# A change to a kernel

A Trainium2 kernel in raw Bass. Each change is traced through the code before it is run; then its result is given, and at the end why.

## The inputs

From the reference program:

~~~python
D_MODEL = 1024
BATCH = 1
SEQ = 512
DEPTH = 1
CHUNK = 64
Q_BLOCK = 128
POOL_WIDTH = D_MODEL // 2
POOL_WINDOWS = (2, 4, 8, 16)
N_POOL_GROUPS = len(POOL_WINDOWS)
POOL_GROUP = POOL_WIDTH // N_POOL_GROUPS
SB_HEAD_DIM = 64
SB_HEADS = (D_MODEL // 2) // SB_HEAD_DIM
SB_WIDTH = SB_HEADS * SB_HEAD_DIM
IN_WIDTH = POOL_WIDTH + 3 * SB_WIDTH
N_BRANCHES = 2
D_FF = 4 * D_MODEL
RMS_EPS = 1e-6
DEPTH_2 = 2
MIX_WIDTH = D_MODEL
MLA_HEADS = 8
MLA_NOPE_DIM = 64
MLA_ROPE_DIM = 32
MLA_V_DIM = 64
MLA_Q_LORA = 384
MLA_KV_LORA = 256
MLA_WIDTH = MLA_HEADS * MLA_V_DIM
ROPE_THETA = 10000.0
CONV_CH = MIX_WIDTH - MLA_WIDTH
CONV_GROUPS = 8
CONV_K = 31
IN_COLS = MLA_Q_LORA + MLA_KV_LORA + MLA_ROPE_DIM + 2 * CONV_CH
D_FF_2 = 2816
FFN_CONV_K = 3
EPS = 1e-6
_drawn_inputs = setup_inputs
def setup_inputs(seed=0):
    out = dict(first_inputs(seed))
    for name, value in second_inputs(seed + 1).items():
        if name != "x":
            out[name + "_2"] = value
    return out
def setup_inputs(seed=0):
    import zlib
    import numpy as np
    out = dict(_drawn_inputs(seed))
    spreads = {}
    factors = {'g_pre_mix': 2.958,
     'pool_scale': 4.649,
     'b_gate': 8.0,
     'g_post_mix': 3.762,
     'g_pre_mlp': 4.089,
     'g_post_mlp': 4.772,
     'g_mix_2': 8.0,
     'g_q_2': 8.0,
     'g_kv_2': 8.0,
     'b_dw_conv_2': 7.993,
     'g_conv_ln_2': 32.679,
     'b_conv_ln_2': 29.356,
     'g_ffn_2': 7.875,
     'b_dw_ffn_2': 8.0,
     'g_final_2': 7.784}
    for name, (base, spread) in spreads.items():
        noise = np.random.default_rng([zlib.crc32(name.encode()), seed]).standard_normal(out[name].shape)
        drawn = base * np.exp(spread * noise) if base else spread * noise
        out[name] = __import__('jax').numpy.asarray(drawn.astype(out[name].dtype))
    for name, factor in factors.items():
        out[name] = (out[name] * factor).astype(out[name].dtype)
    return out
~~~

## The kernel

This version passes the check below. Parts that the changes do not touch are left out, as marked.

~~~python
from contextlib import ExitStack
import concourse.bass as bass
from concourse import mybir
P = 128
D = 1024
S = 512
KT = D // P
HALF_TILES = KT // 2
TT = S // P
EPS = 1e-6
SLOTS = 4
CW = 512
HALF = D // 2
HT = HALF // P
# ... lines 15 to 31 left out
QL, KVL, RD = 384, 256, 32
QT, KVT = QL // P, KVL // P
ND = 64
# ... lines 35 to 55 left out
C_PRE, C_PSC, C_BG, C_POST, C_PMLP, C_QMLP = 0, 8, 12, 28, 36, 44
N_ROWS1 = 52
L_MIX, L_GQ, L_GKV, L_BDW, L_GLN, L_BLN, L_FFN, L_BFF = 0, 8, 11, 13, 17, 21, 25, 33
# ... lines 59 to 67 left out
N_OUT = N_PB1 + HT
N_UP = N_OUT + 2 * KT
N_DOWN = N_UP + F1G * KT
N_END1 = N_DOWN + 2 * F1T
M_A = 0
# ... lines 73 to 92 left out
def ended_in(g):
    done = range(len(FILL)) if g >= STEPS else range(fill_from(g + 1) // 4)
    return [FILL[p] + (2 * (p % 2),) for p in done if 4 * p + 4 > fill_from(min(g, STEPS))]
def first_chunk(l):
    return N_END1 + l * M_END
COUNTS = {
    "w_round": (N_END1, M_END), "w_split": (N_END1, M_END), "w_used": (N_END1, M_END),
    "sq_ready": (3 * KT, 2 * KT + QT + KVT + HT), "sq_added": (3 * (KT - 1), 2 * KT + QT + KVT + HT - 5),
    "stat_ready": (3, 5), "var_ready": (3, 5), "ln_ready": (3, 5), "guess_ready": (3, 5), "newton": (6, 10),
    "rstd_ready": (3, 5), "x_new": (0, 2 * KT), "xg_round": (KT, 2 * KT), "xg_ready": (KT, 2 * KT),
    "a_ready": (F1T, F2T), "as_round": (F1T, F2T), "as_ready": (F1T, F2T), "o_round": (HT, HT), "o_split": (HT, HT),
    "proj_out": (0, 8 + 1), "eps_made": (0, 1), "cn_ready": (0, KVT), "kr_step": (0, 4), "kr_round": (0, 1),
    "kr_ready": (0, 1), "kr_copied": (0, 8), "trig_made": (0, 1), "trig_turned": (0, 2), "glu_sig": (0, 4), "u_ready": (0, 4), "pad_zero": (0, 2), "lat_round": (0, QT + KVT),
    "lat_ready": (0, QT + KVT), "q_made": (0, 2 * PAIRS), "qk_round": (0, 4 * PAIRS), "qk_ready": (0, 4 * PAIRS),
    "s_ready": (0, BLOCKS), "mx_step": (0, BLOCKS), "p_exp": (0, BLOCKS), "p_step": (0, BLOCKS),
# ... lines 108 to 114 left out
def before(l):
    return {name: first + l * each for name, (first, each) in COUNTS.items()}
# ... lines 117 to 138 left out
def two_blocks(nc, x, g_pre_mix, w_in, w_pool_mix, pool_scale, w_br_pool, w_br_sb, w_gate, b_gate,
# ... lines 140 to 142 left out
    with ExitStack() as ctx:
# ... lines 144 to 166 left out
        x_t = sb("x_t", [P, KT, S])
# ... lines 168 to 174 left out
        arena = sb("arena", [P, 32, S])
# ... lines 176 to 178 left out
        ones = sb("ones", [P, P])
        tri = sb("tri", [P, 2, P], F32R)
        cols1 = sb("cols1", [P, N_ROWS1])
        cols_all = sb("cols_all", [P, DEPTH2, N_COLS2])
# ... lines 183 to 187 left out
        sq = sb("sq", [P, 4, S])
        tri_f = sq[:, 3, 0:2 * P].rearrange("p (a n) -> p a n", a=2)
        ssum = sb("ssum", [P, S])
# ... lines 191 to 193 left out
        rstd = sb("rstd", [P, 2, S])
# ... lines 195 to 201 left out
        rows1 = arena[0:N_ROWS1, 14, 0:P]
        rows2 = ssum[0:N_ROWS2, 0:DEPTH2 * P].rearrange("p (l n) -> p l n", l=DEPTH2)
        rows_tap = [rs0[:, 0:P], rs1[:, 0:P]]
        rows_turn = [rs0[:, P:2 * P], rs1[:, P:2 * P]]
        rows_ftap = [r[0:2 * F2T, 0:3 * P].rearrange("p (k n) -> p k n", k=3) for r in (var, rstd[:, 0, :])]
        arena_flat = arena[:, :, :].rearrange("p a n -> p (a n)")
        u_pad = arena_flat[:, 0:HT * (LEFT + S)].rearrange("p (g n) -> p g n", g=HT)
        gates = arena[:, 5:21, :]
        o_f = arena[:, 21:25, :]
        la = arena[:, 25:27, :]
        sp = arena[:, 27:29, :]
        at = arena[:, 29:31, :]
        sq_flat = sq[:, :, :].rearrange("p a n -> p (a n)")
# ... lines 215 to 217 left out
        t_sb = arena[:, 21:25, :]
        t_pb = arena[:, 25:27, :]
        merged = arena[:, 27:29, :]
        mixg = arena[:, 0:8, :]
# ... lines 222 to 227 stand in the diff
        l_lo = split_flat[:, 6 * S + 2 * L_ALL:6 * S + 4 * L_ALL].rearrange("p (h n) -> p h n", h=2)
        at_hi, at_lo = split[:, 17:19, :], split[:, 19:21, :]
        v_f = arena[:, 31, :]
# ... lines 231 to 233 left out
        ckv_f = arena[:, 23:25, :]
        epsv = arena[:, 3, :]
        af = arena[:, 5:9, :]
        gf = arena[:, 9:13, :]
# ... lines 238 to 241 left out
        stacks = [arena_flat[:, first:first + 4 * STACK].rearrange("p (c n) -> p c n", c=4) for first in (18 * S, 9 * S)]
        diag = arena_flat[:, 30 * S:32 * S].rearrange("p (r n) -> p r n", r=GROUPS)
        vv = arena_flat[:, 5 * S:9 * S].rearrange("p (k i n) -> p k i n", k=TT, i=PAIRS)
        prob = arena[:, 23:27, :]
        qf = arena[:, 27:29, :]
        krf = arena[:, 0, :]
# ... lines 248 to 264 left out
        bank_a = ctx.enter_context(nc.psum_tensor("bank_a", [P, 4, S], F32))
        bank_b = ctx.enter_context(nc.psum_tensor("bank_b", [P, 4, S], F32))
        sets = (bank_a, bank_b)
# ... lines 268 to 309 left out
        sq_ready = sem("sq_ready")
        sq_added = sem("sq_added")
        stat_ready = sem("stat_ready")
# ... lines 313 to 354 left out
        mix_out = sem("mix_out")
        xinc_ready = sem("xinc_ready")
# ... lines 357 to 415 left out
        def _(sp_):
# ... lines 417 to 477 left out
            for l in range(DEPTH2):
# ... lines 479 to 491 left out
                for k in range(KT):
                    n = M_KV + k
                    slot = slot_of(n)
# ... lines 495 to 516 left out
                for i in range(PAIRS):
# ... lines 518 to 520 left out
                    slot = slot_of(n)[:, 0:2 * P].rearrange("p (k h c) -> p k h c", k=KVT, h=2)
# ... lines 522 to 525 left out
                    for k in range(QT):
                        n = M_PAIR + i * SLOTS + 1 + k
                        slot = slot_of(n)[:, 0:2 * P]
# ... lines 529 to 549 left out
            sp_.dma_start(gain_fin, g_final.rearrange("(a d) -> a d", a=1).broadcast_to((P, D))).then_inc(gain_land, 16)
# ... lines 551 to 557 left out
        def _(pool):
# ... lines 559 to 579 left out
            def add_squares(count, before_sq, before_add, before_stat):
                for t in range(1, count):
                    pool.wait_ge(sq_ready, before_sq + t + 1)
                    if t == 1 and before_stat:
                        pool.wait_ge(stat_ready, before_stat)
                    if t > 1:
                        pool.wait_ge(sq_added, before_add + t - 1)
                    nc.gpsimd.tensor_tensor(ssum[:, :], sq[:, 0, :] if t == 1 else ssum[:, :], sq[:, t % 4, :],
                                            ALU.add).then_inc(sq_added, 1)
# ... lines 589 to 594 left out
            def pool_group(g):
# ... lines 596 to 601 left out
                src, d, turn = u_pad[:, g, :], 1, 0
                while d < w:
                    lo = LEFT - (w - 2 * d)
                    dst = wsum[:, turn % 2, :]
                    pstep(nc.gpsimd.tensor_tensor(dst[:, lo:LEFT + S], src[:, lo:LEFT + S], src[:, lo - d:LEFT + S - d],
                                                  ALU.add))
                    src, d, turn = dst, 2 * d, turn + 1
                pstep(nc.gpsimd.tensor_tensor(head16[:, 0:w], src[:, LEFT:LEFT + w], consts[:, 4:4 + w], ALU.mult))
                pstep(nc.gpsimd.tensor_tensor(pooled[:, g, 0:w], head16[:, 0:w], pooled[:, g, 0:w], ALU.subtract))
                dst = wsum[:, turn % 2, LEFT + w:LEFT + S]
                pstep(nc.gpsimd.tensor_scalar(dst, src[:, LEFT + w:LEFT + S], 1.0 / w, None, ALU.mult))
                nc.gpsimd.tensor_tensor(pooled[:, g, w:S], dst, pooled[:, g, w:S], ALU.subtract).then_inc(pool_ready, 1)
                pool.wait_ge(pool_ready, g + 1)
            pool.wait_ge(pos_land, 32)
            pool.wait_ge(pool_step, 1)
# ... lines 617 to 627 stand in the diff
                            pool.wait_ge(diag_used, was[diag_used.name] + (j - 1) * GROUPS + r + 1)
                        c = L_TAP + r * (HALF // LANES) + j * SHIFTS
                        taps = cols_all[:, l, c:c + SHIFTS].unsqueeze(2).broadcast_to((P, SHIFTS, LANES))
# ... lines 631 to 634 left out
                add_squares(KVT, sq0 + KT, added0 + KT - 1, was["stat_ready"] + 1)
                add_squares(QT, sq0 + KT + KVT, added0 + KT + KVT - 2, was["stat_ready"] + 2)
# ... lines 637 to 639 left out
                pool.wait_ge(stat_ready, was["stat_ready"] + 4)
                add_squares(KT, sq0 + KT + KVT + QT + HT, added0 + KT + KVT + QT + HT - 4, was["stat_ready"] + 4)
        @block.scalar
        def _(act):
            def split1(n, i=0, per=0):
                s = n % SLOTS
                act.wait_ge(w_land[s], i * (16 * per // SLOTS) + landed1(n))
                if n >= SLOTS:
                    act.wait_ge(w_used, i * per + (n - SLOTS + 1))
                nc.scalar.activation(w_hi[:, s, :], w_raw[:, s, :], ACT.Copy).then_inc(w_round, 1)
# ... lines 650 to 654 left out
            def square(src, t, before_sq, before_add):
                if t >= 4:
                    act.wait_ge(sq_added, before_add + max(t - 4, 1))
                nc.scalar.activation(sq[:, t % 4, :], src, ACT.Square).then_inc(sq_ready, 1)
# ... lines 659 to 670 left out
            def input_squares(t):
                act.wait_ge(x_land[t], 16)
                nc.scalar.activation(x_norm[:, t, :, :], x_in[t], ACT.Square, accum_out=tok[:, 0, t:t + 1]).then_inc(tok_sq, 1)
# ... lines 674 to 686 left out
            for f in range(5, KT):
                nc.scalar.activation(x_t[:, f, :], bank_a[:, f - 4, :], ACT.Copy).then_inc(xt_out, 1)
            def input_hi(f, banks):
                nc.scalar.activation(h_hi[:, f, :], banks[:, f % 4, :], ACT.Copy,
                                     scale=cols1[:, C_PRE + f:C_PRE + f + 1]).then_inc(h_round, 1)
# ... lines 692 to 702 left out
            def put_out(kind, i, b):
# ... lines 704 to 708 left out
                else:
                    for j in range(2):
                        t = 2 * i + j
                        nc.scalar.activation(gates[:, t, :], bank_b[:, b + j, :], ACT.Identity,
                                             bias=cols1[:, C_BG + t:C_BG + t + 1]).then_inc(gate_out, 1)
# ... lines 714 to 790 left out
            for g in range(HT):
                nc.scalar.activation(h_hi[:, HT + g, :], bank_b[:, g, :], ACT.Copy,
                                     scale=cols1[:, C_PSC + g:C_PSC + g + 1]).then_inc(y_round, 1)
            sigmoid_gates(2)
            for k in range(HT):
                split1(N_PB0 + k)
# ... lines 797 to 805 left out
            for k in range(HT):
                split1(N_SB1 + k)
            merge_hi(0)
            for k in range(HT):
                split1(N_PB1 + k)
            for k in range(HT):
                split1(N_OUT + k)
            act.wait_ge(w_used, N_PB1 + HT)
            merge_hi(1)
# ... lines 815 to 820 stand in the diff
                        act.wait_ge(post_made, 3 * number + f - 3)
                    else:
                        act.wait_ge(w_used, last_chunk + 1)
                    square(sets[f // 4][:, f % 4, :], f, before_sq, before_add)
            def post_guess(number):
                act.wait_ge(stat_ready, number)
                if number == 1:
                    act.wait_ge(eps_set, 1)
                nc.scalar.activation(rs0[:, :], bank_a[:, 0, :], ACT.Ln, scale=1.0 / D, bias=eps_col[:, :]).then_inc(ln_ready, 1)
                act.wait_ge(ln_ready, number)
                nc.scalar.activation(rs1[:, :], rs0[:, :], ACT.Exp, scale=-0.5).then_inc(guess_ready, 1)
            post_squares(range(4), 0, N_OUT + KT - 1, 0, 0)
            for k in range(N_OUT + KT + SLOTS, N_UP + 2):
                split1(k)
            post_squares(range(4, KT), 0, N_UP - 1, 0, 0)
            split1(N_UP + 2)
            post_guess(1)
            split1(N_UP + 3)
            for f in range(KT):
# ... lines 840 to 848 stand in the diff
                for j in range(4):
                    t = 4 * g + j
                    if t >= 4:
                        act.wait_ge(a_ready, i * (4 * gper) + (t - 3))
                    nc.scalar.activation(relu[:, j, :], set_[:, j, :], ACT.Relu).then_inc(relu_out, 1)
                split1(N_UP + SLOTS + (1 + g) * KT, i, gper * KT)
                for j in range(4):
                    t = 4 * g + j
                    act.wait_ge(relu_out, i * (4 * gper) + (t + 1))
                    nc.scalar.activation(relu[:, j, :], relu[:, j, :], ACT.Square).then_inc(relu_sq, 1)
                for k in range(1, 4):
                    split1(N_UP + SLOTS + (1 + g) * KT + k, i, gper * KT)
            for k in range(4, KT):
                split1(N_UP + SLOTS + k)
            rsqrt_guess(2)
            up1_out(0)
            with act.Fori(0, F1G // 2 - 1) as i:
                for g in range(1, 3):
                    for k in range(4, KT):
                        split1(N_UP + SLOTS + g * KT + k, i, 2 * KT)
                    up1_out(g, i, 2)
            def act_split(acts, k, first=0, i=0):
                act.wait_ge(a_ready, i * 4 + (first + k + 1))
# ... lines 872 to 874 left out
            for k in range(4, KT):
                split1(N_UP + SLOTS + (F1G - 1) * KT + k)
            up1_out(F1G - 1)
            def act_pair(split_, acts, n, k, first=0, i=0):
                for two in range(2):
                    split_(n + 2 * two, i, 8)
                    split_(n + 2 * two + 1, i, 8)
                    act_split(acts, k + two, first, i)
            with act.Fori(0, F1T // 4 - 1) as i:
                for two in range(2):
                    act_pair(split1, act1, N_DOWN + 8 + 4 * two, 4 + 2 * two, 0, i)
            def split_layer(l, n, i=0, per=0):
                s, c = (first_chunk(l) + n) % SLOTS, width2(n)
                act.wait_ge(w_land[s], i * (16 * pieces2(n) * per // SLOTS) + landed2(l, n))
# ... lines 889 to 899 stand in the diff
                sq0, added0, norm0 = was["sq_ready"], was["sq_added"], was["var_ready"]
                def split2(n, i=0, per=0):
                    split_layer(l, n, i, per)
                for f in range(KT):
                    if l == 0:
                        act.wait_ge(x_new1, KT + f + 1)
                    else:
# ... lines 907 to 914 stand in the diff
                rsqrt_guess(norm0 + 1)
                for k in range(KT):
                    split2(M_G + SLOTS + k)
# ... lines 918 to 921 left out
                for k in range(4, KT):
                    split2(M_KV + k)
                for k in range(4):
                    split2(M_Q + k)
                for t in range(KVT):
                    square(bank_a[:, t, :], t, sq0 + KT, added0 + KT - 1)
                split2(M_Q + 4)
                act.wait_ge(kr_step, was[kr_step.name] + 4)
                nc.scalar.activation(kr_hi[ND:P, :], rot[ND:P, 0, :], ACT.Copy).then_inc(kr_round, 1)
                split2(M_Q + 5)
                rsqrt_guess(norm0 + 2)
                split2(M_Q + 6)
                split2(M_Q + 7)
                for t in range(KVT):
                    act.wait_ge(cn_ready, was[cn_ready.name] + t + 1)
                    nc.scalar.activation(lat_hi[:, QT + t, :], ckv_f[:, t, :], ACT.Copy).then_inc(lat_round, 1)
# ... lines 938 to 954 left out
                def base(j):
                    act.wait_ge(diag_used, was[diag_used.name] + (j + 1) * GROUPS)
                    nc.scalar.activation(conv[:, j, :], conv_banks[j], ACT.Identity,
                                         bias=cols_all[:, l, L_BDW + j:L_BDW + j + 1]).then_inc(conv_ready, 1)
                act.wait_ge(w_used, was[w_used.name] + M_Q + KT)
                for t in range(QT):
                    nc.scalar.activation(lat_hi[:, t, :], bank_b[:, t, :], ACT.Copy,
                                         scale=cols_all[:, l, L_GQ + t:L_GQ + t + 1]).then_inc(lat_round, 1)
                split2(M_PAIR + 1)
                act.wait_ge(sq_added, added0 + KT - 1 + KVT - 1)
# ... lines 965 to 1040 left out
                for j in range(HT):
                    act.wait_ge(ln_out, was[ln_out.name] + j + 1)
                    nc.scalar.activation(un[:, j, :], conv[:, j, :], ACT.Silu, scale=cols_all[:, l, L_GLN + j:L_GLN + j + 1],
                                         bias=cols_all[:, l, L_BLN + j:L_BLN + j + 1]).then_inc(silu_ready, 1)
# ... lines 1045 to 1050 left out
                def input_hi(turn):
                    f = UP_ORDER[turn]
                    act.wait_ge(x_new, was["x_new"] + turn + 1)
                    nc.scalar.activation(h_hi[:, f, :], x_t[:, f, :], ACT.Copy,
                                         scale=cols_all[:, l, L_FFN + f:L_FFN + f + 1]).then_inc(xg_round, 1)
# ... lines 1056 to 1069 left out
                def mid_and_silu(g, i=0, gper=0):
                    if g:
                        act.wait_ge(a_ready, was[a_ready.name] + i * (2 * gper) + 2 * g)
                    for j in range(4):
                        tile = i * (2 * gper) + (2 * g + j % 2 + F2T * (j // 2))
                        act.wait_ge(z_out, was[z_out.name] + i * (4 * gper) + (4 * g + j + 1))
                        nc.scalar.activation(cz[:, j, :], zp[:, j, 1:1 + S], ACT.Identity,
                                             scale=cols_all[:, l, bass.ds(tile + (L_FTAP + 2 * F2T), 1)],
                                             bias=cols_all[:, l, bass.ds(tile + L_BFF, 1)]).then_inc(z_mid, 1)
# ... lines 1079 to 1124 left out
        def _(dve):
            def tt(out_, a, b, op):
                return nc.vector.tensor_tensor(out_, a, b, op)
            def stt(out_, a, s, b, op0, op1):
                return nc.vector.scalar_tensor_tensor(out=out_, in0=a, scalar=s, in1=b, op0=op0, op1=op1)
            def rest(out_, full, hi):
                return tt(out_, full, hi.bitcast(F32), ALU.subtract)
            def split_lo(n, c=CW, i=0, per=0):
                s = n % SLOTS
                dve.wait_ge(w_round, i * per + (n + 1))
                rest(w_lo[:, s, 0:c], w_raw[:, s, 0:c], w_hi[:, s, 0:c]).then_inc(w_split, 1)
            def rstd_of(number, bank, slot, width=D, beside=None):
                if beside is not None:
                    beside()
                    dve.wait_ge(ln_ready, number)
                dve.wait_ge(stat_ready, number)
                nc.vector.tensor_scalar(var[:, :], bank, 1.0 / width, EPS, ALU.mult, ALU.add).then_inc(var_ready, 1)
                dve.wait_ge(guess_ready, number)
                tt(rs0[:, :], rs1[:, :], rs1[:, :], ALU.mult).then_inc(newton, 1)
                dve.wait_ge(newton, 2 * number - 1)
                stt(rs0[:, :], rs0[:, :], -0.5, var[:, :], ALU.mult, ALU.mult).then_inc(newton, 1)
                dve.wait_ge(newton, 2 * number)
                stt(rstd[:, slot, :], rs0[:, :], 1.5, rs1[:, :], ALU.add, ALU.mult).then_inc(rstd_ready, 1)
            def rstd_into(number, bank, width, beside=None):
                dve.wait_ge(stat_ready, number)
                nc.vector.tensor_scalar(var[:, :], bank, 1.0 / width, EPS, ALU.mult, ALU.add).then_inc(var_ready, 1)
                if beside is not None:
                    beside()
                dve.wait_ge(guess_ready, number)
                tt(rs0[:, :], rs1[:, :], rs1[:, :], ALU.mult).then_inc(newton, 1)
                dve.wait_ge(newton, 2 * number - 1)
                stt(rs0[:, :], rs0[:, :], -0.5, var[:, :], ALU.mult, ALU.mult).then_inc(newton, 1)
# ... lines 1157 to 1171 stand in the diff
                nc.vector.tensor_scalar(tok[:, 2, c], tok[:, 2, c], 1.0 / D, EPS, ALU.mult, ALU.add).then_inc(tok_step, 1)
            def tokens_rstd(number, c):
                dve.wait_ge(tok_guess, 2 * number + 2)
                tt(tok[:, 5, c], tok[:, 4, c], tok[:, 4, c], ALU.mult).then_inc(tok_step, 1)
                dve.wait_ge(tok_step, 5 * number + 3)
                stt(tok[:, 5, c], tok[:, 5, c], -0.5, tok[:, 2, c], ALU.mult, ALU.mult).then_inc(tok_step, 1)
                dve.wait_ge(tok_step, 5 * number + 4)
                stt(tok[:, 6, c], tok[:, 5, c], 1.5, tok[:, 4, c], ALU.add, ALU.mult).then_inc(tok_step, 1)
                dve.wait_ge(tok_step, 5 * number + 5)
            def input_var(pair):
                c = slice(2 * pair, 2 * pair + 2)
                dve.wait_ge(tok_sq, 2 * pair + 2)
                nc.vector.tensor_scalar(tok[:, 2, c], tok[:, 0, c], 1.0 / D, EPS, ALU.mult, ALU.add).then_inc(in_step, 1)
            def input_rstd(pair):
                c = slice(2 * pair, 2 * pair + 2)
                dve.wait_ge(in_guess, 2 * pair + 2)
                tt(tok[:, 5, c], tok[:, 4, c], tok[:, 4, c], ALU.mult).then_inc(in_step, 1)
                dve.wait_ge(in_step, 4 * pair + 2)
                stt(tok[:, 5, c], tok[:, 5, c], -0.5, tok[:, 2, c], ALU.mult, ALU.mult).then_inc(in_step, 1)
                dve.wait_ge(in_step, 4 * pair + 3)
                stt(tok[:, 6, c], tok[:, 5, c], 1.5, tok[:, 4, c], ALU.add, ALU.mult).then_inc(in_step, 1)
# ... lines 1193 to 1200 left out
            nc.vector.tensor_copy(cols1[:, :], bank_b[:, 0, 0:N_ROWS1]).then_inc(cols_out, 1)
# ... lines 1202 to 1210 left out
            nc.vector.tensor_copy(x_t[:, 4, :], bank_a[:, 0, :]).then_inc(xt_out_b, 1)
# ... lines 1212 to 1247 left out
            nc.vector.memset(cols_all[:, :, :], 0.0).then_inc(cols_zero, 1)
            dve.wait_ge(consts_made, 7)
            def rest_out(kind, i, b):
                if kind == "qk":
                    dve.wait_ge(stage_round, 3 * i + 1)
                    stt(q_lo[i % 2], bank_b[:, b, :], Q_SCALE, q_hi[i % 2].bitcast(F32), ALU.mult, ALU.subtract).then_inc(stage_ready, 1)
# ... lines 1254 to 1268 left out
            for g in range(STEPS + 1):
                m = g - 1
                if g < STEPS:
                    n, d = z_size(g), mask_size(g)
                    dve.wait_ge(soft_ready, g + 1)
                    stt(sp[:, g % 2, 0:n], bank_a[:, g % 2, 0:n], 0.0, la[:, g % 2, 0:n], ALU.max, ALU.add).then_inc(sp_step, 1)
                    dve.wait_ge(sp_step, 2 * g + 1)
                    tt(sp[:, g % 2, 0:d], sp[:, g % 2, 0:d], later[:, 2 * P - d:], ALU.mult).then_inc(sp_step, 1)
                if g >= 1:
                    d1 = mask_size(m)
                    dve.wait_ge(attn_exp, m + 1)
                    stt(at[:, m % 2, 0:d1], at[:, m % 2, 0:d1], BIG, later[:, 2 * P - d1:], ALU.min, ALU.mult).then_inc(attn_masked, 1)
# ... lines 1281 to 1314 left out
            for f in range(4):
                nc.vector.tensor_copy(x_t[:, f, :], bank_a[:, f, :]).then_inc(xt_out_late, 1)
# ... lines 1317 to 1334 left out
            def attention_gated(half):
                dve.wait_ge(w_used, (N_SB0, N_SB1)[half] + HT)
                dve.wait_ge(gate_ready, (1, 3)[half])
                for j in range(4):
                    tt(t_sb[:, j, :], bank_a[:, j, :], gates[:, 8 + 4 * half + j, :], ALU.mult).then_inc(sb_out, 1)
            def merge(half):
                dve.wait_ge(w_used, (N_PB0, N_PB1)[half] + HT)
                dve.wait_ge(gate_ready, (2, 4)[half])
                for j in range(5):
                    if j < 4:
                        tt(t_pb[:, j % 2, :], bank_b[:, j, :], gates[:, 4 * half + j, :], ALU.mult).then_inc(pb_out, 1)
# ... lines 1346 to 1349 left out
                    if j < 4:
                        dve.wait_ge(pb_out, 4 * half + j + 1)
                        dve.wait_ge(sb_out, 4 * half + j + 1)
                        tt(merged[:, j % 2, :], t_pb[:, j % 2, :], t_sb[:, j, :], ALU.add).then_inc(merge_ready, 1)
            attention_gated(0)
            for k in range(HT):
                split_lo(N_SB1 + k)
            merge(0)
            for k in range(HT):
                split_lo(N_PB1 + k)
# ... lines 1360 to 1362 left out
            attention_gated(1)
            for k in range(HT):
                split_lo(N_OUT + k)
# ... lines 1366 to 1404 stand in the diff
                    t = 4 * g + j
                    if j == 1:
                        split_lo(N_UP + SLOTS + (1 + g) * KT, CW, i, gper * KT)
                    dve.wait_ge(relu_sq, i * (4 * gper) + (t + 1))
                    tt(act1[:, i * (4 * gper) + t, :], relu[:, j, :], r2, ALU.mult).then_inc(a_ready, 1)
                for k in range(1, 4):
                    split_lo(N_UP + SLOTS + (1 + g) * KT + k, CW, i, gper * KT)
            for k in range(4, KT):
                split_lo(N_UP + SLOTS + k)
            rstd_of(2, bank_b[:, 3, :], 0)
            dve.wait_ge(rstd_ready, 2)
            tt(r2, rstd[:, 0, :], rstd[:, 0, :], ALU.mult).then_inc(r2_ready, 1)
            dve.wait_ge(r2_ready, 1)
            up1_act(0)
            with dve.Fori(0, F1G // 2 - 1) as i:
                for g in range(1, 3):
                    for k in range(4, KT):
                        split_lo(N_UP + SLOTS + g * KT + k, CW, i, 2 * KT)
                    up1_act(g, i, 2)
            def act_lo(acts, k, first=0, i=0):
                dve.wait_ge(as_round, i * 4 + (first + k + 1))
                rest(as_lo[:, k % 4, :], acts[:, i * 4 + k, :], as_hi[:, k % 4, :]).then_inc(as_ready, 1)
            def lo_pair(acts, n, k, first=0, i=0):
                for two in range(2):
                    split_lo(n + 2 * two, CW, i, 8)
                    split_lo(n + 2 * two + 1, CW, i, 8)
                    act_lo(acts, k + two, first, i)
            for k in range(4):
                act_lo(act1, k)
            for k in range(4, KT):
                split_lo(N_UP + SLOTS + (F1G - 1) * KT + k)
            up1_act(F1G - 1)
# ... lines 1437 to 1453 stand in the diff
                def input_lo(f, number, col):
                    dve.wait_ge(xg_round, was["xg_round"] + number)
                    stt(h_lo[:, f, :], x_t[:, f, :], cols_all[:, l, col + f:col + f + 1], h_hi[:, f, :].bitcast(F32),
                        ALU.mult, ALU.subtract).then_inc(xg_ready, 1)
                def x_add(f, set_):
                    tt(x_t[:, f, :], x_t[:, f, :], set_[:, f % 4, :], ALU.add).then_inc(x_new, 1)
                if l > 0:
                    dve.wait_ge(w_used, m0 - 2)
                    for f in range(KT + 1):
                        if f == 4:
                            dve.wait_ge(w_used, m0)
                        if f < KT:
                            x_add(f, sets[f // 4])
                        if f >= 1:
# ... lines 1468 to 1473 stand in the diff
                    split_lo(m0 + n, width2(n))
                for k in range(4, KT):
                    split2_lo(M_A + SLOTS + k)
                rstd_of(norm0 + 1, bank_b[:, 3, :], 1)
                dve.wait_ge(rstd_ready, norm0 + 1)
                norm = rstd[:, 1, :]
                def projected(dst, bank):
                    tt(dst, bank, norm, ALU.mult).then_inc(proj_out, 1)
# ... lines 1482 to 1489 left out
                for j in range(4):
                    dve.wait_ge(glu_sig, was[glu_sig.name] + j + 1)
                    tt(upad[:, j, HALO:HALO + S], af[:, j, :], gf[:, j, :], ALU.mult).then_inc(u_ready, 1)
# ... lines 1493 to 1499 left out
                stt(krf[ND:P, :], bank_a[ND:P, 2, :], 1.0 / MLA_SCALE, norm[ND:P, :], ALU.mult, ALU.mult).then_inc(proj_out, 1)
                dve.wait_ge(proj_out, was[proj_out.name] + 8 + 1)
                dve.wait_ge(trig_step, 12)
                first, second = slice(ND, ND + RD), slice(ND + RD, P)
                tt(rot[first, 0, :], krf[first, :], trig[first, :], ALU.mult).then_inc(kr_step, 1)
                tt(rot[first, 1, :], krf[second, :], trig[second, :], ALU.mult).then_inc(kr_step, 1)
                split2_lo(M_Q + 4)
                dve.wait_ge(kr_step, was[kr_step.name] + 2)
                tt(rot[first, 0, :], rot[first, 0, :], rot[first, 1, :], ALU.add).then_inc(kr_step, 1)
                dve.wait_ge(kr_step, was[kr_step.name] + 3)
                nc.vector.tensor_copy(rot[second, 0, :], rot[first, 0, :]).then_inc(kr_step, 1)
                def rstd_after(number, bank, width, beside=None):
                    dve.wait_ge(stat_ready, number)
                    dve.wait_ge(eps_made, was[eps_made.name] + 1)
                    stt(var[:, :], bank, 1.0 / width, epsv, ALU.mult, ALU.add).then_inc(var_ready, 1)
# ... lines 1515 to 1517 left out
                    tt(rs0[:, :], rs1[:, :], rs1[:, :], ALU.mult).then_inc(newton, 1)
                    dve.wait_ge(newton, 2 * number - 1)
                    stt(rs0[:, :], rs0[:, :], -0.5, var[:, :], ALU.mult, ALU.mult).then_inc(newton, 1)
                    dve.wait_ge(newton, 2 * number)
                    stt(rstd[:, 0, :], rs0[:, :], 1.5, rs1[:, :], ALU.add, ALU.mult).then_inc(rstd_ready, 1)
# ... lines 1523 to 1533 left out
                for t in range(KVT):
                    dve.wait_ge(lat_round, was[lat_round.name] + t + 1)
                    rest(lat_lo[:, QT + t, :], ckv_f[:, t, :], lat_hi[:, QT + t, :]).then_inc(lat_ready, 1)
# ... lines 1537 to 1547 left out
                tt(trig_q[0], trig[:, :], rstd[:, 0, :], ALU.mult).then_inc(trig_made, 1)
                def make_q(i, hd):
# ... lines 1550 to 1555 left out
                    tt(qf[:, hd, :], q_bank(i, hd), trig_q[hd], ALU.mult).then_inc(q_made, 1)
# ... lines 1557 to 1606 left out
                for j in range(HT):
                    stt(conv[:, j, :], bank_b[:, 3, :], -1.0 / HALF, conv[:, j, :], ALU.mult, ALU.add).then_inc(dev_ready, 1)
# ... lines 1609 to 1614 left out
                for j in range(HT):
                    tt(conv[:, j, :], conv[:, j, :], rstd[:, 0, :], ALU.mult).then_inc(ln_out, 1)
# ... lines 1617 to 1639 left out
                def ffn_tiles(g, i=0, gper=0):
# ... lines 1641 to 1644 left out
                    for j in range(4):
                        tt(zp[:, j, 1:1 + S], sets[(g + 1) % 2][:, j, :], rstd[:, 1, :], ALU.mult).then_inc(z_out, 1)
                    for tap, done in ((0, z_tap), (2, z_conv)):
                        for j in range(4):
                            tile = i * (2 * gper) + (2 * g + j % 2 + F2T * (j // 2))
                            first = z_tap if tap else z_mid
                            dve.wait_ge(first, was[first.name] + z0 + (j + 1))
                            stt(cz[:, j, :], zp[:, j, tap:tap + S],
                                cols_all[:, l, bass.ds(tile + (L_FTAP + tap * 2 * F2T), 1)], cz[:, j, :],
                                ALU.mult, ALU.add).then_inc(done, 1)
# ... lines 1655 to 1704 left out
        def _(pe):
# ... lines 1706 to 1712 left out
            def wide(set_, s, b_hi, b_lo, start, stop, tiles=4, late=None):
                order = list(range(tiles))
                if late is not None:
                    order.remove(late[0])
                    order.append(late[0])
                for j in order:
                    if late is not None and j == late[0]:
                        pe.wait_ge(late[1], late[2])
                    c = slice(j * P, j * P + P)
                    last = mm3(set_[:, j, :], w_hi[:, s, c], w_lo[:, s, c], b_hi, b_lo, start, stop)
                last.then_inc(w_used, 1)
# ... lines 1724 to 1735 stand in the diff
                    c = slice(j * P, j * P + P)
                    for k in range(2):
                        last = mm3(bank_b[:, j, :], w_hi[:, two[k], c], w_lo[:, two[k], c], b_hi[k], b_lo[k], False, k == 1)
# ... lines 1739 to 1748 left out
            def normed(half, t):
                pe.wait_ge((xn_first, xn_second)[half], t + 1)
                for f in range(4):
                    last = nc.tensor.transpose(sets[1 - half][:, f, t * P:t * P + P], x_norm[:, t, half, f * P:f * P + P], ident[:, :])
# ... lines 1753 to 1888 left out
            for half, branch_out in enumerate((sb_out, pb_out)):
                pe.wait_ge(branch_out, 8)
                for k in range(KT - 2 * half):
                    s = use(N_OUT + half * KT + k)
                    pe.wait_ge(merge_split, k + 1)
# ... lines 1894 to 1900 stand in the diff
                    if g == 0:
                        pe.wait_ge(xg_ready, k + 1)
# ... lines 1903 to 1909 stand in the diff
                up1(bank_b, 1, i, 2, (3, var_ready, 2))
                pe.wait_ge(relu_out, i * 8 + 4)
                up1(bank_a, 2, i, 2)
                pe.wait_ge(relu_out, i * 8 + 8)
            up1(bank_b, F1G - 1)
            def down_pair(n, p, first, last, as_before, i=0):
                for c in range(2 if last and n == N_DOWN else 4):
# ... lines 1917 to 1919 left out
                    wide(sets[half], s, as_hi[:, (2 * p + k) % 4, :], as_lo[:, (2 * p + k) % 4, :],
                         first and k == 0, last and k == 1)
                if last and n == N_DOWN:
                    last_two(N_END1 - 2, [as_hi[:, (2 * p + k) % 4, :] for k in range(2)], [as_lo[:, (2 * p + k) % 4, :] for k in range(2)])
# ... lines 1924 to 1960 left out
            def down_tokens(n, as_before, emptied):
# ... lines 1962 to 1976 left out
                for t in range(TT):
                    for c in range(4):
                        k, half = pair_of(c)
                        s = use(n + 4 * p + c)
                        pe.wait_ge(as_ready, as_before + 2 * p + k + 1)
                        last = token_tile(t, half, s, 2 * p + k, k == 1)
# ... lines 1983 to 1989 stand in the diff
                def project(set_, n0, tiles, late=None):
                    for k in range(KT):
                        s = use(m0 + n0 + k)
                        pe.wait_ge(xg_ready, was[xg_ready.name] + k + 1)
                        wide(set_, s, h_hi[:, k, :], h_lo[:, k, :], k == 0, k == KT - 1, tiles, late if k == 0 else None)
                if l > 0:
                    pe.wait_ge(x_new, was["x_new"] - HT)
                project(bank_a, M_A, 4)
                if l > 0:
                    pe.wait_ge(x_new, was["x_new"])
                total(bank_b[:, 3, :], added0 + KT - 1)
# ... lines 2001 to 2053 left out
                pe.wait_ge(lat_ready, was[lat_ready.name] + KVT + QT)
                pe.wait_ge(sq_ready, was[sq_ready.name] + KT + KVT + QT)
# ... lines 2056 to 2097 left out
                def beside(i, m):
                    if m == 2 * TT - 1 and i + 2 < PAIRS:
                        pe.wait_ge(q_made, was[q_made.name] + 2 * i + 4)
                        keys(i + 2)
                    elif 2 <= m < 2 + QT and i + 1 < PAIRS:
                        if m == 2:
                            pe.wait_ge(qk_ready, was[qk_ready.name] + (i + 1) * 4 + 2)
                            if i == 0:
                                pe.wait_ge(conv_ready, was[conv_ready.name] + 2)
                        queries(i + 1, m - 2)
# ... lines 2108 to 2148 left out
                def up2(set_, g, i=0, gper=0, late=None):
                    for turn, k in enumerate(UP_ORDER if g == 0 else range(KT)):
                        s = use(m0 + M_UP + g * KT + turn, i, gper * KT)
                        if g == 0:
                            pe.wait_ge(xg_ready, was["xg_ready"] + KT + turn + 1)
# ... lines 2154 to 2203 left out
~~~

## The check

Each version is built for the chip and then run in the instruction-level simulator with its race detector on. The run must end, and the outputs must be finite and agree with the reference within bounds. A version can fail by a data race, a semaphore race, a deadlock, NaN or inf, wrong values, a read of memory that it has not written, or a refusal by the build. The simulator fills memory that was never written with NaN and refuses most reads of bytes that still belong to an earlier tile. The race detector takes semaphore waits and drains, with what follows from them, as order. Queue order serves between TensorE's matmuls and transposes, except in the row-tile case below; on another engine it does not order a compute instruction's write after an earlier compute instruction's read, whatever the distance. It also counts as data races, when nothing orders them, two engines on one PSUM bank and 32-partition quadrant, reads included; two matmuls from different row tiles of one tiling mode into one bank and quadrant; and two Pool instructions in which different Q7 cores both read or both write the same 16 partitions, the cores being counted from each operand's start partition. A wait on an engine's compute instruction covers its earlier compute instructions. Most reads of SBUF or PSUM bytes last written under another tensor's name are refused, padding included.

## Change 1, to the kernel above

~~~diff
--- before.py
+++ after.py
@@ -222,6 +222,7 @@
         xinc = arena[:, 8:12, :]
         act1 = arena
         relu = sq
+        x_sq = arena[:, 12:20, :]
         split_flat = split[:, :, :].rearrange("p a n -> p (a n)")
         q_hi, q_lo, k_hi, k_lo, v_hi, v_lo = ((arena_r[:, 15 + n, :], split[:, n, :]) for n in range(6))
         l_hi = split_flat[:, 6 * S:6 * S + 2 * L_ALL].rearrange("p (h n) -> p h n", h=2)
@@ -617,11 +618,10 @@
             for g in range(HT):
                 pool.wait_ge(u_out, g + 1)
                 pool_group(g)
-            add_squares(KT, KT, KT - 1, 1)
             for l in range(DEPTH2):
                 was = before(l)
                 sq0, added0 = was["sq_ready"], was["sq_added"]
-                add_squares(KT, sq0, added0, was["stat_ready"])
+                pool.wait_ge(sq_added, added0 + KT - 1)
                 def diagonals(j):
                     for r in range(GROUPS):
                         if j > 0:
@@ -815,6 +815,8 @@
             for k in range(N_OUT + SLOTS, N_OUT + KT + SLOTS):
                 split1(k)
             nc.scalar.preload_act_table_set(LN_EXP)
+            def x_square(f):
+                nc.scalar.activation(x_sq[:, f, :], x_t[:, f, :], ACT.Square).then_inc(sq_ready, 1)
             def post_squares(tiles, number, last_chunk, before_sq, before_add):
                 for f in tiles:
                     if f >= 4 and f < KT - 1:
@@ -840,9 +842,9 @@
                 act.wait_ge(x_new1, f + 1)
                 nc.scalar.activation(h_hi[:, f, :], x_t[:, f, :], ACT.Copy,
                                      scale=cols1[:, C_PMLP + f:C_PMLP + f + 1]).then_inc(xg_round, 1)
-                square(x_t[:, f, :], f, KT, KT - 1)
-                if f >= 4:
-                    split1(N_UP + f)
+                if 3 <= f < KT - 1:
+                    split1(N_UP + f + 1)
+                x_square(f)
             def up1_out(g, i=0, gper=0):
                 set_ = sets[g % 2]
                 act.wait_ge(w_used, i * (gper * KT) + (N_UP + g * KT + KT))
@@ -889,11 +891,11 @@
                 act.wait_ge(w_used, i * per + (first_chunk(l) + n - SLOTS + 1))
                 nc.scalar.activation(w_hi[:, s, 0:c], w_raw[:, s, 0:c], ACT.Copy).then_inc(w_round, 1)
             post_squares(range(4), 1, N_END1 - 3, 2 * KT, 2 * (KT - 1))
-            for n in range(2):
+            post_squares(range(4, KT), 1, N_END1 - 1, 2 * KT, 2 * (KT - 1))
+            for n in range(3):
                 split_layer(0, n)
-            post_squares(range(4, KT), 1, N_END1 - 1, 2 * KT, 2 * (KT - 1))
-            split_layer(0, 2)
             post_guess(3)
+            split_layer(0, 3)
             act.wait_ge(cols_out, 1 + 3 * DEPTH2)
             for l in range(DEPTH2):
                 was = before(l)
@@ -907,8 +909,10 @@
                         act.wait_ge(x_new, was["x_new"] - KT + f + 1)
                     nc.scalar.activation(h_hi[:, f, :], x_t[:, f, :], ACT.Copy,
                                          scale=cols_all[:, l, L_MIX + f:L_MIX + f + 1]).then_inc(xg_round, 1)
-                    square(x_t[:, f, :], f, sq0, added0)
-                    if f >= 3:
+                    if l == 0 and 3 <= f < KT - 1:
+                        split2(M_A + f + 1)
+                    x_square(f)
+                    if l > 0 and f >= 3:
                         split2(M_A + f)
                 for k in range(4, KT):
                     split2(M_A + SLOTS + k)
@@ -1157,15 +1161,17 @@
                 dve.wait_ge(newton, 2 * number)
                 stt(rstd[:, 0, :], rs0[:, :], 1.5, rs1[:, :], ALU.add, ALU.mult).then_inc(rstd_ready, 1)
                 dve.wait_ge(rstd_ready, number)
-            def add_square(t, before_sq, before_add, before_stat):
+            def add_square(t, before_sq, before_add, before_stat, wide_ring=False):
                 if t == 0:
                     return
+                ring = x_sq if wide_ring else sq
+                at_ = t if wide_ring else t % 4
                 dve.wait_ge(sq_ready, before_sq + t + 1)
                 if t == 1 and before_stat:
                     dve.wait_ge(stat_ready, before_stat)
                 if t > 1:
                     dve.wait_ge(sq_added, before_add + t - 1)
-                tt(ssum[:, :], sq[:, 0, :] if t == 1 else ssum[:, :], sq[:, t % 4, :], ALU.add).then_inc(sq_added, 1)
+                tt(ssum[:, :], ring[:, 0, :] if t == 1 else ssum[:, :], ring[:, at_, :], ALU.add).then_inc(sq_added, 1)
             def tokens_var(number, c):
                 tt(tok[:, 2, c], tok[:, 0, c], tok[:, 1, c], ALU.add).then_inc(tok_step, 1)
                 dve.wait_ge(tok_step, 5 * number + 1)
@@ -1366,39 +1372,47 @@
             merge(1)
             for n in range(N_OUT + SLOTS, N_OUT + KT + SLOTS):
                 split_lo(n)
-            def post_out(tiles, col, before_sq, before_add, before_stat):
-                for f in tiles:
-                    dve.wait_ge(sq_ready, before_sq + f + 1)
-                    if f < KT - 1:
-                        add_square(f, before_sq, before_add, before_stat)
-                    nc.vector.tensor_scalar(mixg[:, f, :], sets[f // 4][:, f % 4, :], cols1[:, col + f:col + f + 1],
-                                            None, ALU.mult).then_inc(mix_out, 1)
-            def x_update(slot, turn, gains, beside=None):
-                dve.wait_ge(mix_out, KT * (turn + 1))
+            def post_out(f, col):
+                nc.vector.tensor_scalar(mixg[:, f, :], bank_a[:, f, :], cols1[:, col + f:col + f + 1],
+                                        None, ALU.mult).then_inc(mix_out, 1)
+            def x_update(slot, turn, gains, col, squares, beside=None):
+                def xinc_of(f):
+                    if f < 4:
+                        dve.wait_ge(mix_out, KT * turn + f + 1)
+                        tt(xinc[:, f % 4, :], mixg[:, f, :], rstd[:, slot, :], ALU.mult).then_inc(xinc_ready, 1)
+                    else:
+                        stt(xinc[:, f % 4, :], bank_b[:, f % 4, :], cols1[:, col + f:col + f + 1], rstd[:, slot, :],
+                            ALU.mult, ALU.mult).then_inc(xinc_ready, 1)
+                xinc_of(0)
                 for f in range(KT):
-                    if f == 0:
-                        tt(xinc[:, 0, :], mixg[:, 0, :], rstd[:, slot, :], ALU.mult).then_inc(xinc_ready, 1)
                     dve.wait_ge(xinc_ready, turn * KT + f + 1)
                     tt(x_t[:, f, :], x_t[:, f, :], xinc[:, f % 4, :], ALU.add).then_inc(x_new1, 1)
                     if f + 1 < KT:
-                        tt(xinc[:, (f + 1) % 4, :], mixg[:, f + 1, :], rstd[:, slot, :], ALU.mult).then_inc(xinc_ready, 1)
+                        xinc_of(f + 1)
+                    if 2 <= f < 4:
+                        add_square(f - 1, *squares, True)
                     dve.wait_ge(xg_round, turn * KT + f + 1)
                     stt(h_lo[:, f, :], x_t[:, f, :], gains[:, f:f + 1],
                         h_hi[:, f, :].bitcast(F32), ALU.mult, ALU.subtract).then_inc(xg_ready, 1)
-                    if beside is not None:
-                        beside(f)
-            post_out(range(4), C_POST, 0, 0, 0)
+                    beside(f)
+                for t in range(3, KT):
+                    add_square(t, *squares, True)
+            for f in range(4):
+                dve.wait_ge(sq_ready, f + 1)
+                add_square(f, 0, 0, 0)
+                post_out(f, C_POST)
             for n in range(N_OUT + KT + SLOTS, N_UP + 2):
                 split_lo(n)
-            post_out(range(4, KT), C_POST, 0, 0, 0)
+            for f in range(4, KT - 1):
+                add_square(f, 0, 0, 0)
             rstd_of(1, bank_a[:, 0, :], 1, D, lambda: split_lo(N_UP + 2))
             dve.wait_ge(rstd_ready, 1)
             def up_split(e):
-                if e >= 4:
-                    split_lo(N_UP + e)
-                elif e == 1:
+                if e == 1:
                     split_lo(N_UP + 3)
-            x_update(1, 0, cols1[:, C_PMLP:C_PMLP + KT], up_split)
+                elif 3 <= e < KT - 1:
+                    split_lo(N_UP + e + 1)
+            x_update(1, 0, cols1[:, C_PMLP:C_PMLP + KT], C_POST, (KT, KT - 1, 1), up_split)
             r2 = rstd[:, 1, :]
             def up1_act(g, i=0, gper=0):
                 for j in range(4):
@@ -1437,17 +1451,28 @@
             with dve.Fori(0, F1T // 4 - 1) as i:
                 for two in range(2):
                     lo_pair(act1, N_DOWN + 8 + 4 * two, 4 + 2 * two, 0, i)
-            post_out(range(4), C_QMLP, 2 * KT, 2 * (KT - 1), 2)
-            for n in range(2):
-                split_lo(N_END1 + n)
-            post_out(range(4, KT), C_QMLP, 2 * KT, 2 * (KT - 1), 2)
-            rstd_of(3, bank_a[:, 0, :], 1, D, lambda: split_lo(N_END1 + 2))
+            for f in range(1, 4):
+                add_square(f, 2 * KT, 2 * (KT - 1), 2)
+            for f in range(4, KT - 1):
+                if f < KT - 2:
+                    post_out(f - 4, C_QMLP)
+                add_square(f, 2 * KT, 2 * (KT - 1), 2)
+            for f in range(2, 4):
+                post_out(f, C_QMLP)
+            def first_splits():
+                for n in range(3):
+                    split_lo(N_END1 + n)
+            rstd_of(3, bank_a[:, 0, :], 1, D, first_splits)
             dve.wait_ge(rstd_ready, 3)
             dve.wait_ge(cols_out, 1 + 3 * DEPTH2)
             def input_split(e):
-                if e >= 3:
-                    split_lo(N_END1 + e)
-            x_update(1, 1, cols_all[:, 0, L_MIX:L_MIX + KT], input_split)
+                if e == 1:
+                    split_lo(N_END1 + 3)
+                elif 3 <= e < KT - 1:
+                    split_lo(N_END1 + e + 1)
+            first = before(0)
+            x_update(1, 1, cols_all[:, 0, L_MIX:L_MIX + KT], C_QMLP,
+                     (first["sq_ready"], first["sq_added"], first["stat_ready"]), input_split)
             for l in range(DEPTH2):
                 was = before(l)
                 m0, sq0, added0, norm0 = first_chunk(l), was["sq_ready"], was["sq_added"], was["var_ready"]
@@ -1468,6 +1493,10 @@
                             input_lo(f - 1, f, L_MIX)
                         if f >= 4:
                             split_lo(m0 + f - 1)
+                        elif f >= 2:
+                            add_square(f - 1, sq0, added0, was["stat_ready"], True)
+                    for t in range(3, KT):
+                        add_square(t, sq0, added0, was["stat_ready"], True)
                 nc.vector.memset(upad[:, :, 0:HALO], 0.0).then_inc(pad_zero, 1)
                 nc.vector.memset(upad[:, :, HALO + S:CPAD], 0.0).then_inc(pad_zero, 1)
                 def split2_lo(n):
@@ -1724,12 +1753,20 @@
             def total(bank, added):
                 pe.wait_ge(sq_added, added)
                 nc.tensor.matmul(bank, ones[:, :], ssum[:, :], start=True, stop=True).then_inc(stat_ready, 1)
-            def total_squares(before_sq, before_add, before_mix):
+            def total_squares(before_sq, before_add, before_mix, last_first):
+                def of_sum(start):
+                    pe.wait_ge(sq_added, before_add + KT - 2)
+                    return nc.tensor.matmul(bank_a[:, 0, :], ones[:, :], ssum[:, :], start=start, stop=not start)
+                def of_last(start):
+                    pe.wait_ge(sq_ready, before_sq + KT)
+                    return nc.tensor.matmul(bank_a[:, 0, :], ones[:, :], sq[:, 3, :], start=start, stop=not start)
                 pe.wait_ge(mix_out, before_mix + 1)
-                pe.wait_ge(sq_added, before_add + KT - 2)
-                nc.tensor.matmul(bank_a[:, 0, :], ones[:, :], ssum[:, :], start=True, stop=False).then_inc(sq_added, 1)
-                pe.wait_ge(sq_ready, before_sq + KT)
-                nc.tensor.matmul(bank_a[:, 0, :], ones[:, :], sq[:, 3, :], start=False, stop=True).then_inc(stat_ready, 1)
+                if last_first:
+                    of_last(True).then_inc(sq_added, 1)
+                    of_sum(False).then_inc(stat_ready, 1)
+                else:
+                    of_sum(True).then_inc(sq_added, 1)
+                    of_last(False).then_inc(stat_ready, 1)
             def last_two(n, b_hi, b_lo):
                 two = [use(n), use(n + 1)]
                 for j in range(4):
@@ -1894,7 +1931,7 @@
                     wide(sets[half], s, h_hi[:, k, :], h_lo[:, k, :], k == 0, k == KT - 1)
             last_two(N_UP - 2, [h_hi[:, k, :] for k in (KT - 2, KT - 1)],
                      [h_lo[:, k, :] for k in (KT - 2, KT - 1)])
-            total_squares(0, 0, 0)
+            total_squares(0, 0, 0, False)
             def up1(set_, g, i=0, gper=0, late=None):
                 for k in range(KT):
                     s = use(N_UP + g * KT + k, i, gper * KT)
@@ -1903,7 +1940,7 @@
                     wide(set_, s, h_hi[:, k, :], h_lo[:, k, :], k == 0, k == KT - 1, late=late if k == 0 else None)
             pe.wait_ge(var_ready, 1)
             pe.wait_ge(ln_ready, 1)
-            pe.wait_ge(mix_out, KT)
+            pe.wait_ge(mix_out, 4)
             up1(bank_a, 0)
             total(bank_b[:, 3, :], 2 * (KT - 1))
             with pe.Fori(0, F1G // 2 - 1) as i:
@@ -1983,7 +2020,7 @@
                         if k == 1:
                             last.then_inc(yt_made, 1)
             down_all(N_DOWN, F1T // 2, 0, relu_out, 4 * (F1G - 1))
-            total_squares(2 * KT, 2 * (KT - 1), KT)
+            total_squares(2 * KT, 2 * (KT - 1), KT, True)
             for l in range(DEPTH2):
                 was = before(l)
                 m0, added0, norm0 = first_chunk(l), was["sq_added"], was["var_ready"]
~~~

### Trace

1. Hunks in order.
 - Views: `x_sq = arena[:, 12:20, :]`, eight tiles.
 - Pool: two `add_squares` calls go. The KT pass of each layer becomes a wait on `sq_added`.
 - ACT: `x_square` writes `x_sq`. The splits near both x updates and at layer 0 move.
 - DVE `add_square`: gains a ring choice.
 - DVE `post_out`: handles one tile of `bank_a`. `x_update` reads `mixg` for f<4 and `bank_b` for f>=4, and does the additions.
 - DVE second post norm and layer 1: additions and splits are reordered.
 - PE: `total_squares` gains an order flag and `up1` waits `mix_out` 4. The second call passes True.

2. `x_sq` bytes in the first update. Could `gates` (tiles 5 to 20) still be read? `x_square(f)` follows `act.wait_ge(x_new1, f + 1)`, a DVE increment issued after both merges, and a wait on an engine's compute instruction covers its earlier compute ones. `mixg` is tiles 0-7 and `xinc` 8-11, so both are disjoint. The later `act1` writes to tiles 12-19 come after `rstd_of(2, ...)`, which waits `stat_ready` 2, whose matmul waited for `sq_added` 14. Writer and reader both use the `arena` name. Ordered.

3. Squares count in update 0. The post adds are t=1..3 and 4..6, six in all, and PE's `of_sum` adds one: `sq_added` 7. Then `add_square(t, KT, KT - 1, 1, True)` for t=1,2 at f=2,3 and t=3..7 after the loop gives 14. `total(bank_b[:, 3, :], 2 * (KT - 1))` needs 14. Each wait is 7+t-1, met by the previous add. For t=1, `stat_ready` 1 is already reached, so `ssum` is free to overwrite. The count agrees.

4. PSUM in update 0. DVE now reads `bank_b` during the update. The first PE write to `bank_b` there is the total, which waits for the eighth tile's adds, issued after the last `bank_b` read. The write to `bank_a` by `up1(bank_a, 0)` waits `var_ready` 1, `ln_ready` 1 and `mix_out` 4, which cover the ACT squares, the var read and the four `post_out` reads. Each `post_out(f, C_POST)` itself waits `sq_ready` f+1, so ACT has left that bank. No two engines meet there.

5. Splits in update 0. ACT at f=3 does `split1(N_UP + 4)`, which needs `w_used` N_UP+1, so chunk N_UP must be finished with `xg_ready` 1; DVE issued that at f=0. DVE `up_split(3)` needs `w_round` N_UP+5, given by that same split. The last trip is f=6: chunk N_UP+7, needing chunk N_UP+3 used and `xg_ready` 4. DVE's `add_square(1)` at f=2 needs `x_square(1)`, which ACT issues at f=1. No cycle here.

6. Relu over `sq`. `up1_out(0)` waits for PE's chunk N_UP+7. PE has by then finished its `sq[:, 3, :]` matmul, and DVE's adds 1..6 preceded `of_sum`. Closed.

7. `mix_out`. Formerly each turn gave eight increments. How many now? `post_out` has the only printed `.then_inc(mix_out, 1)`. In the first norm, `for f in range(4)` calls it four times: 1..4. The first `x_update` waits `KT * turn + f + 1` with turn 0: 1..4, met. In the second norm, f=4,5 call `post_out(0)` and `post_out(1)`, f=6 fails `f < KT - 2`, and then `range(2, 4)` adds two: the total is 8.

8. Who waits above 8? `total_squares(2 * KT, 2 * (KT - 1), KT, True)` begins with `pe.wait_ge(mix_out, before_mix + 1)`, that is 9. The wait is outside the `last_first` branch. Could an increment in unprinted lines raise it? The old turn waits were 8 and 16, exactly the sixteen old `post_out` calls, and an extra one would have let the old wait for 9 pass before tile 0 had been copied out of `bank_a[:, 0, :]`. The printed text gives no other producer.

9. Could DVE supply the ninth later? After its eighth, DVE enters `rstd_of(3, ...)`: `first_splits`, then `dve.wait_ge(ln_ready, 3)`. `ln_ready` 3 comes from ACT's `post_guess(3)`, which waits `stat_ready` 3. Stat 1 is the first post norm, 2 the `total`, and 3 the second matmul of this very `total_squares`. PE is stopped in front of it. Past that point the second `x_update` would itself wait `KT * 1 + 0 + 1` = 9, and no later `post_out` exists. PE, ACT and DVE stand still, and Pool waits for `sq_added` 28.

10. Remaining places. With True, `of_last` needs only `sq_ready` 24 and raises `sq_added`, while `of_sum` waits 14+6=20. Five DVE adds plus PE's own increment make 20, so that wait could be met without the sixth add, as could DVE's own add waits. A semaphore race would follow, but both matmuls lie behind the wait for 9, so neither issues.

11. Layer 1 and the `upad` memset. The view's bytes are in omitted lines. Adds 1..6 are confirmed by the wait of add 7, and this part follows the stop in any case.

12. Weighing. The first update traces clean. The wait for `mix_out` 9 with only 8 increments holds on every schedule and precedes the reordered matmuls, so the `sq_added` mix-up ranks second. The forecast is a hang at the second post norm.

Verdict before the run: it deadlocks (chance of passing: 3 in 100).

### Result

The version deadlocked.

~~~text
DeadlockException: Deadlock detected!
simulate(): machine quiescent with 15 timeline(s) still parked — deadlock:
  The program has branches, so an instruction said to be still to come may never run.
  Core 0: PE is stuck at I-11120 (EventSemaphore, just before kernel.py:1762): mix_out (Sem183) is 8 and must be >= 9. Everything found on this core that adds to it has run; DVE I-6157 (TensorScalarPtr, 
~~~

## Trying a fix

Steps 7 to 9 found it: DVE makes 4 + 4 `mix_out` increments, and PE waits for `before_mix + 1` = 9. Both turns need base 4. Step 10's slip is mended too: PE's early `sq_added` increment goes, and `COUNTS` starts one lower. The message is cut after "TensorScalarPtr,".

~~~diff
--- before.py
+++ after.py
@@ -98,5 +98,5 @@
 COUNTS = {
     "w_round": (N_END1, M_END), "w_split": (N_END1, M_END), "w_used": (N_END1, M_END),
-    "sq_ready": (3 * KT, 2 * KT + QT + KVT + HT), "sq_added": (3 * (KT - 1), 2 * KT + QT + KVT + HT - 5),
+    "sq_ready": (3 * KT, 2 * KT + QT + KVT + HT), "sq_added": (3 * (KT - 1) - 1, 2 * KT + QT + KVT + HT - 5),
     "stat_ready": (3, 5), "var_ready": (3, 5), "ln_ready": (3, 5), "guess_ready": (3, 5), "newton": (6, 10),
     "rstd_ready": (3, 5), "x_new": (0, 2 * KT), "xg_round": (KT, 2 * KT), "xg_ready": (KT, 2 * KT),
@@ -1379,5 +1379,5 @@
                 def xinc_of(f):
                     if f < 4:
-                        dve.wait_ge(mix_out, KT * turn + f + 1)
+                        dve.wait_ge(mix_out, 4 * turn + f + 1)
                         tt(xinc[:, f % 4, :], mixg[:, f, :], rstd[:, slot, :], ALU.mult).then_inc(xinc_ready, 1)
                     else:
@@ -1763,5 +1763,5 @@
                 pe.wait_ge(mix_out, before_mix + 1)
                 if last_first:
-                    of_last(True).then_inc(sq_added, 1)
+                    of_last(True)
                     of_sum(False).then_inc(stat_ready, 1)
                 else:
@@ -2021,5 +2021,5 @@
                             last.then_inc(yt_made, 1)
             down_all(N_DOWN, F1T // 2, 0, relu_out, 4 * (F1G - 1))
-            total_squares(2 * KT, 2 * (KT - 1), KT, True)
+            total_squares(2 * KT, 2 * (KT - 1), 4, True)
             for l in range(DEPTH2):
                 was = before(l)
~~~

PE's wait becomes 5, met by `post_out(0)`, and the second update waits for 5 to 8. `of_sum` now needs all six adds, 14 + 6 = 20, and `before(0)` starts at 20, so layer 0's total waits for 27. The risks are a left-out line that hard-codes 21 for `sq_added`, and `x_sq` bytes in the layers, where several views are left out; both look less likely than a pass. Chance of passing: 72 in 100.

The patched version passed the check.

The run confirms, for all the edits together, that the hang is gone and that no semaphore race shows; it was not run on a chip, and no edit was tested alone. The patch cures the fault and keeps `of_last` first. "Both turns need base 4" is false: in `4 * turn + f + 1` turn 0 keeps base 0, and only turn 1 has base 4. The forecast's risks guessed at left-out lines.

## Why change 1 failed

The rule comes from the code: a wait on a counted semaphore ends only if its increments reach the number. Before the change eight `post_out` tiles per norm made 16 increments, so every wait was met.

The second fault has its own rule: where every increment adds 1, as on `sq_added`, an increment that a wait did not count is safe only if it is ordered after the wait or after the increments that the wait counted. PE's increment on `of_last` followed `sq_ready` 24, which ACT may give after only three of the six adds. Before the change that increment sat behind the wait for all six.

A chip would hang too: the Trainium skill's page on debugging hangs lists unsatisfiable semaphore waits as a cause.

The trace in hindsight. The forecast was right. Steps 7 to 9 decided it, and the message settles step 8's doubt about unprinted producers.

Step 4 has one false phrase, "itself waits `sq_ready` f+1": the new `post_out` holds no wait; the loop's `dve.wait_ge(sq_ready, f + 1)` stands before it. Its conclusion stands. Step 8's "sixteen old `post_out` calls" is also wrong: the old code called `post_out` four times, over four tiles each, which made sixteen increments. Its argument about those increments stands.

Step 10's second fault recounts correctly: 14 + 5 + 1 = 20. It was not run, since PE stopped first. The patched version lacks it: `of_last(True)` carries no increment, and `COUNTS` starts `sq_added` at 20. Step 11 left `upad` open on omitted lines; the patched version ran past that point and passed.

To carry over. When a change alters how often a helper increments a semaphore, recount every wait on it, on every engine and for later turns, including base offsets passed as arguments such as `before_mix`. When it reorders two instructions that carry increments, check what each increment still follows.
